# A change to a kernel

A Trainium2 kernel in raw Bass. Each change is traced through the code before it is run; then its result is given, and at the end why.

## The inputs

From the reference program:

~~~python
D_MODEL = 1024
BATCH = 1
SEQ = 256
DEPTH = 2
GRID_W = 64
CTX_LEN = 256
HEAD_DIM = 64
N_HEADS_A = 8
N_KV_A = 2
N_HEADS_B = 8
N_KV_B = 2
N_HEADS_N = 8
BRANCH_WIDTH = 8 * HEAD_DIM
N_BRANCHES = 3
Q_BLOCK = 128
WINDOW = 128
NA_ROWS = 8
NA_COLS = 16
ROPE_THETA = 10000.0
N_EXPERTS = 16
N_GROUPS = 4
EXPERTS_PER_GROUP = N_EXPERTS // N_GROUPS
TOP_K = 2
D_FF_EXPERT = 512
EPS = 1e-6
NEG_INF = -1e30
ATTN_SCALE = HEAD_DIM ** -0.5
IN_SPLITS = (N_HEADS_A * HEAD_DIM, N_KV_A * HEAD_DIM, N_KV_A * HEAD_DIM,
             N_HEADS_B * HEAD_DIM, N_KV_B * HEAD_DIM, N_KV_B * HEAD_DIM,
             N_HEADS_N * HEAD_DIM, N_HEADS_N * HEAD_DIM, N_HEADS_N * HEAD_DIM,
             N_BRANCHES * D_MODEL)
IN_COLS = sum(IN_SPLITS)
IN_OFFSETS = tuple(int(o) for o in np.cumsum(IN_SPLITS)[:-1])
kernel_name = 'hybrid_dit_parallel_attn_moe'
_drawn_inputs = setup_inputs
def setup_inputs(seed: int = 0) -> dict:
    key = jax.random.key(seed)
    ks = jax.random.split(key, 24)
    def nrm(k, shape, s):
        return jax.random.normal(k, shape, jnp.float32) * s
    return {
        'x': nrm(ks[0], (BATCH, SEQ, D_MODEL), 1.0),
        'c': nrm(ks[1], (BATCH, D_MODEL), 1.0),
        'ctx': nrm(ks[2], (BATCH, CTX_LEN, D_MODEL), 1.0),
        'c_ctx': nrm(ks[3], (D_MODEL,), 1.0),
        'w_mod': nrm(ks[4], (DEPTH, D_MODEL, 6 * D_MODEL), 0.5 * D_MODEL ** -0.5),
        'b_mod': nrm(ks[5], (DEPTH, 6 * D_MODEL), 0.02),
        'norm1': 1.0 + nrm(ks[6], (DEPTH, D_MODEL), 0.1),
        'norm2': 1.0 + nrm(ks[7], (DEPTH, D_MODEL), 0.1),
        'w_in': nrm(ks[8], (DEPTH, D_MODEL, IN_COLS), D_MODEL ** -0.5),
        'q_norm_a': 1.0 + nrm(ks[9], (DEPTH, HEAD_DIM), 0.1),
        'k_norm_a': 1.0 + nrm(ks[10], (DEPTH, HEAD_DIM), 0.1),
        'sink_b': nrm(ks[11], (DEPTH, N_HEADS_B), 1.0),
        'rpb_n': nrm(ks[12], (DEPTH, N_HEADS_N, 2 * NA_ROWS - 1, 2 * NA_COLS - 1), 0.5),
        'w_branch': nrm(ks[13], (DEPTH, N_BRANCHES, BRANCH_WIDTH, D_MODEL), BRANCH_WIDTH ** -0.5),
        'w_out': nrm(ks[14], (DEPTH, D_MODEL, D_MODEL), D_MODEL ** -0.5),
        'w_router': nrm(ks[15], (D_MODEL, N_EXPERTS), D_MODEL ** -0.5),
        'router_bias': nrm(ks[16], (N_EXPERTS,), 0.01),
        'w_e_gate': nrm(ks[17], (DEPTH, N_EXPERTS, D_MODEL, D_FF_EXPERT), D_MODEL ** -0.5),
        'w_e_up': nrm(ks[18], (DEPTH, N_EXPERTS, D_MODEL, D_FF_EXPERT), D_MODEL ** -0.5),
        'w_e_down': nrm(ks[19], (DEPTH, N_EXPERTS, D_FF_EXPERT, D_MODEL), D_FF_EXPERT ** -0.5),
        'final_norm': 1.0 + nrm(ks[20], (D_MODEL,), 0.1),
    }
def setup_inputs(seed=0):
    import zlib
    import numpy as np
    out = dict(_drawn_inputs(seed))
    spreads = {}
    factors = {'q_norm_a': 5.666, 'k_norm_a': 3.109, 'sink_b': 8.0}
    for name, (base, spread) in spreads.items():
        noise = np.random.default_rng([zlib.crc32(name.encode()), seed]).standard_normal(out[name].shape)
        drawn = base * np.exp(spread * noise) if base else spread * noise
        out[name] = jnp.asarray(drawn.astype(out[name].dtype))
    for name, factor in factors.items():
        out[name] = (out[name] * factor).astype(out[name].dtype)
    return out
~~~

## The kernel

This version passes the check below. Parts that the changes do not touch are left out, as marked.

~~~python
from contextlib import ExitStack
import concourse.bass as bass
from concourse import mybir
F32 = mybir.dt.float32
F16 = mybir.dt.float16
BF16 = mybir.dt.bfloat16
I32 = mybir.dt.int32
ALU = mybir.AluOpType
ACT = mybir.ActivationFunctionType
AX = mybir.AxisListType.X
P = 128
D = 1024
KD = D // P
L = 2
SEQ, CTX = 256, 256
NT = (SEQ + CTX) // P
NLAT = SEQ // P
DH = 64
H = 8
NB = 3
BW = H * DH
GRID_W = 64
CW = 512
NE = 16
NBIAS = 4
NPROB = 6
HALF = P // 2
# ... lines 28 to 30 left out
CAP = P
PASS = NE * CAP
# ... lines 33 to 38 stand in the diff
NEG = -1e30
A, B, N = range(NB)
# ... lines 41 to 51 left out
M_BAND = 0
M_COLWIN = M_BAND + NLAT * CW
M_COLS = M_COLWIN + SEQ
# ... lines 55 to 61 left out
    nq = len(queries(l))
# ... lines 63 to 74 left out
def half_mods(l):
    if l == 0:
        return [(0, j, s) for j in range(FIRST, NMOD) for s in range(2)] + [(1, j, s) for j in range(FIRST) for s in range(2)]
    return [(1, j, 0) for j in range(FIRST, NMOD)]
def late_mods(l):
    steps = {}
    for i, (lm, j, _) in enumerate(half_mods(l)):
# ... lines 82 to 88 stand in the diff
    if q < 2:
        return True
    return q % 2 == 0 if l == 0 else q < 2 + HEAVY[l]
def first_row(l, q):
    return sum(CAP if full_rows(l, i) else HALF for i in range(q))
def fulls(n):
    return sum(full_rows(*divmod(i, NE)) for i in range(n))
def y_stores(l, q):
    return sum(1 if full_rows(*divmod(i, NE)) else 2 for i in range(NE * l + q + 1) if i % 2 == q % 2)
def stored_before(l, q):
    return y_stores(l, q) - (1 if full_rows(l, q) else 2)
# ... lines 100 to 106 stand in the diff
    i, nq = 0, len(queries(l))
    for n in range(NB):
        uses.append(((f"wb{n}", l), 1000 + i + 2 * nq - 1))
        for half in range(2):
# ... lines 111 to 116 left out
def plan_units():
    sections, landed, held, place = [], {}, {}, []
    total, last, done = [0] * SLOTS, [None] * SLOTS, [-SLOTS] * SLOTS
    for l in range(L):
        order, late = [], set()
        for key, end in unit_uses(l):
            slot = min(range(SLOTS), key=lambda s: (done[s], s))
# ... lines 124 to 137 left out
def build(nc, t_in, out):
    x, c, ctx_in, c_ctx = t_in["x"], t_in["c"], t_in["ctx"], t_in["c_ctx"]
    sections, landed, held, place = plan_units()
# ... lines 141 to 144 left out
    with ExitStack() as es:
        def sb(name, shape, dt=F32):
            return es.enter_context(nc.sbuf_tensor(name + "_sb", shape, dt))
        def sem(name):
            return es.enter_context(nc.semaphore(name))
        ring = sb("ring", [P, SLOTS, KD, CW])
        X = sb("X", [P, NT, D])
        HT = sb("HT", [P, KD, NT * P])
        QR = sb("QR", [P, NB * 4 * NT * P])
        KR = sb("KR", [P, 6 * D])
        MB = sb("MB", [P, 4 * D])
# ... lines 156 to 162 stand in the diff
        rbias = sb("rbias", [P, NE])
        ssq = sb("ssq", [P, NT])
        rms = sb("rms", [P, NT])
        rstd = sb("rstd", [P, NT])
# ... lines 167 to 169 left out
        cT = sb("cT", [P, KD, 2])
# ... lines 171 to 180 left out
        slot_i = sb("slot_i", [P, 2, NT], I32)
        order = sb("order", [P, NE], I32)
        sp_idx = sb("sp_idx", [P, 1], I32)
# ... lines 184 to 189 stand in the diff
        WR = [ring[:, s] for s in range(SLOTS)]
        wdown = [ring[:, s].rearrange("p a b -> p (a b)").rearrange("p (k n) -> p k n", k=4) for s in range(SLOTS)]
        qT = [QR[:, b * 4 * NT * P:(b + 1) * 4 * NT * P].rearrange("p (j n) -> p j n", j=4) for b in range(NB)]
# ... lines 193 to 198 left out
        modb = MB[:, :].rearrange("p (s a n) -> p s a n", s=2, a=2)
# ... lines 200 to 214 left out
        bias = [WK[:, SEQ * i:SEQ * i + SEQ] for i in range(NBIAS)]
        probs = [MB[:, 520 * i:520 * i + CW + 1] for i in range(NPROB)]
        hn = [WK[:, D * i:D * i + D] for i in range(2)]
        PT = [WK[:, 1024 + 512 * i:1536 + 512 * i].rearrange("p (k q) -> p k q", k=4) for i in range(2)]
        sg = [WK[:, 512 * i:512 * i + 512] for i in range(2)]
        junk = [[MB[:, D * t:D * t + D] for t in range(NT)],
# ... lines 221 to 243 stand in the diff
        hg = [QR[:, D * i:D * i + D] for i in range(2)]
        hgT = [HT[:, 2 * i:2 * i + 2].rearrange("p a (b n) -> p (a b) n", b=4) for i in range(2)]
        esg = QR[:, 4096:4608]
# ... lines 247 to 252 left out
        w_in_slot = [sem(f"w_in_slot{s}") for s in range(SLOTS)]
        tab_in = sem("tab_in")
        const_in = sem("const_in")
# ... lines 256 to 268 stand in the diff
        mod_store = [sem(f"mod_store{i}") for i in range(4)]
        modb_in = sem("modb_in")
# ... lines 271 to 274 left out
        hn_ready = sem("hn_ready")
        h_tr = sem("h_tr")
        h_copied = sem("h_copied")
# ... lines 278 to 288 left out
        bias_ready = sem("bias_ready")
# ... lines 290 to 297 left out
        branch_mm = sem("branch_mm")
# ... lines 299 to 313 left out
        flag_ready = sem("flag_ready")
        hg_in = [sem(f"hg_in{i}") for i in range(2)]
        hg_tr = sem("hg_tr")
# ... lines 317 to 330 left out
        sp = [{n: sem(f"sp{l}_{n}") for n in (
            "onehot", "idx_mm", "idx", "pad", "rows_in", "w_in", "hg_tr", "hgT", "up_mm", "silu", "a", "a_tr", "aT",
            "down_mm", "y", "stored", "step")} for l in range(L)]
        def releases(key):
# ... lines 335 to 341 stand in the diff
            if key[0] == "expert":
                _, l, s = key
                done = (eg_mm, eu_mm, ed_mm)[s % 3]
# ... lines 345 to 351 left out
            if name.startswith("g"):
                n, half = int(name[1]), int(name[2])
# ... lines 354 to 361 left out
        def _(eng):
# ... lines 363 to 418 left out
            for l in range(L):
# ... lines 420 to 441 left out
                eng.wait_ge(flag_ready, l + 1)
                most = eng.value_load(flag[0:1, 0:1], min_val=0, max_val=NT * P)
                with eng.If(most > CAP):
# ... lines 445 to 447 left out
                    with eng.Fori(0, NT - 1) as r:
                        with eng.Fori(0, NE) as e:
                            n = r * NE + e
                            eng.wait_ge(q["onehot"], n + 1)
                            for j in range(3):
                                dst = wdown[2] if j == 2 else WR[j]
                                eng.dma_start(dst, expert_source(l, e, j)).then_inc(q["w_in"], 16)
                    eng.wait_ge(q["w_in"], 48 * NE * (NT - 1))
                    eng.wait_ge(q["stored"], 16 * NE * (NT - 1))
        @block.gpsimd
        def _(eng):
            dma = eng.dma_start
# ... lines 460 to 481 stand in the diff
            dma(wr[:, :, :], t_in["w_router"].rearrange("(k p) e -> p k e", p=P)).then_inc(const_in, 16)
            def load_gout(l, part):
# ... lines 484 to 486 left out
            for l in range(L):
                nq = len(queries(l))
                M0, M = before(att_pairs, l), len(att_pairs(l))
                for i, name in enumerate(("q_norm_a", "k_norm_a")):
                    dma(gq[:, i], t_in[name][l].unsqueeze(0).broadcast_to([P, DH])).then_inc(gq_in, 16)
                if l == 0:
                    eng.wait_ge(const_in, 80)
                eng.wait_ge(nat_copied, NAT[l])
                some = t_in["x"][:, 0:HALF].broadcast_to([first_row(l, NE) // HALF, HALF, D])
                dma(hs_d[l][0:first_row(l, NE)].rearrange("(c p) d -> c p d", p=HALF), some).then_inc(rows_set, 16)
# ... lines 497 to 523 stand in the diff
                    eng.wait_ge(hn_ready, NT * (2 * l + 1) + t + 1)
                    dma(h2_d[l][P * t:P * t + P], h2n[t]).then_inc(h2_store[t % 2], 16)
                eng.wait_ge(x_att, before(out_jobs, l) + 2 * nq)
# ... lines 527 to 536 left out
                def load_rows(q):
                    n = NE * l + q
                    rows = CAP if full_rows(l, q) else HALF
# ... lines 540 to 549 stand in the diff
                        load_rows(q + 3)
                    n = NE * l + q
                    eng.wait_ge(yd_lo, n + 1)
                    eng.wait_ge(yd_hi, fulls(n + 1))
                    if full_rows(l, q):
                        dma(y_d[l][first_row(l, q):first_row(l, q) + CAP], yd[q % 2]).then_inc(y_out[q % 2], 16)
                    else:
                        for half in range(2):
                            rows = slice(first_row(l, q), first_row(l, q) + HALF)
                            dma(y_d[l][rows, CW * half:CW * half + CW],
                                yd[q % 2][HALF * half:HALF * half + HALF, 0:CW]).then_inc(y_out[q % 2], 16)
# ... lines 561 to 570 left out
                with eng.If(most > CAP):
                    q = sp[l]
                    with eng.Fori(0, NT - 1) as r:
                        with eng.Fori(0, NE) as e:
# ... lines 575 to 583 left out
                            dma(y_d[l][bass.ds(row, CAP)], yd[0]).then_inc(q["stored"], 16)
                            eng.wait_ge(q["stored"], 16 * (n + 1))
# ... lines 586 to 588 left out
            dma(modb[:, 0, 0], t_in["final_norm"].unsqueeze(0).broadcast_to([P, D])).then_inc(const_in, 16)
            for t in range(NLAT):
                eng.wait_ge(hn_ready, NT * 3 + NLAT + t + 1)
                dma(out[0, P * t:P * t + P], hn[t % 2]).then_inc(out_store, 16)
            eng.wait_ge(out_store, 16 * NLAT)
        @block.scalar
        def _(eng):
# ... lines 596 to 598 left out
            eng.dma_start(tab[:, :], t_in["tab"]).then_inc(tab_in, 16)
            for t in range(NLAT):
                eng.dma_start(X[:, t], x[0, P * t:P * t + P]).then_inc(x_in, 16)
# ... lines 602 to 609 stand in the diff
                act(squares[t], X[:, t], ACT.Square, accum_out=ssq[:, t:t + 1]).then_inc(sq_done, 1)
                n_norm += 1
                eng.wait_ge(sq_done, n_norm)
                act(rms[:, t:t + 1], ssq[:, t:t + 1], ACT.Sqrt, bias=tab[:, T_EPS:T_EPS + 1], scale=1.0 / D)\
                    .then_inc(rms_done, 1)
            def copy_h(n, t):
                eng.wait_ge(h_tr, n + 1)
# ... lines 617 to 622 stand in the diff
            for l in range(L):
# ... lines 624 to 649 stand in the diff
                    nonlocal n_nat
                    eng.wait_ge(nat_tr, n_nat + 1)
                    src = bank[4 + n_nat % 2][:, :].rearrange("p (j q) -> p j q", j=4)
                    cols = slice(P * t, P * t + P)
                    if u == "kvab":
                        dst = KR[:, 0:1024].rearrange("p (j n) -> p j n", j=2)[:, :, cols]
                        act(dst, src[:, 0:2], ACT.Copy).then_inc(nat_copied, 1)
                    else:
                        dst = kT[N] if u == "kn" else qT["abn".index(u[1])]
                        act(dst[:, :, cols], src, ACT.Copy).then_inc(nat_copied, 1)
# ... lines 660 to 782 left out
                with eng.If(most > CAP):
# ... lines 784 to 786 left out
                    with eng.Fori(0, (NT - 1) * NE) as n:
                        eng.wait_ge(q["hg_tr"], n + 1)
                        for g in range(2):
                            src = bank[6 + g][:, :].rearrange("p (k q) -> p k q", k=4)
                            act(hgT[0][:, 4 * g:4 * g + 4], src, ACT.Copy).then_inc(q["hgT"], 1)
# ... lines 792 to 797 left out
        def _(eng):
            tt, ts, stt = eng.tensor_tensor, eng.tensor_scalar, eng.scalar_tensor_tensor
            steps = [0]
            def link(ins):
# ... lines 802 to 823 stand in the diff
                slot, count = landed["mod", lm, j]
                eng.wait_ge(w_in_slot[slot], count)
                if n >= 4:
                    eng.wait_ge(acc_used, n // 2 - 1)
# ... lines 828 to 831 left out
                stt(a, WR[slot][:, KD - 1], cT[:, KD - 1, strm:strm + 1], a, ALU.mult, ALU.add).then_inc(acc_ready, 1)
            def late_rows(l, m):
                lm, j, first, end = late_mods(l)[m]
# ... lines 835 to 855 stand in the diff
                nonlocal n_norm
                n_norm += 1
                eng.wait_ge(rms_done, n_norm)
                link(eng.reciprocal(rstd[:, t:t + 1], rms[:, t:t + 1]))
            def modulated(t, dst):
                nonlocal n_hn
                s = 0 if t < NLAT else 1
                inverse_root(t)
                if n_hn >= 2:
                    eng.wait_ge(h_tr, n_hn - 1)
# ... lines 866 to 878 stand in the diff
                def heads(v, k):
                    return v.rearrange("p (h d) -> p h d", h=k)
                def normed(pb, k, gain, scale_in_root):
# ... lines 882 to 884 left out
                    if scale_in_root:
                        ts(hss[:, 0:k], hss[:, 0:k], DH * EPS, None, ALU.add).then_inc(hms_done, 1)
                    else:
                        ts(hss[:, 0:k], hss[:, 0:k], 1.0 / DH, EPS, ALU.mult, ALU.add).then_inc(hms_done, 1)
# ... lines 889 to 1026 left out
                eng.wait_ge(merged, before(merge_jobs, l) + len(merge_jobs(l)))
                eng.wait_ge(gout_in, 32 * (2 * l + 1))
                for i, (t, half) in enumerate(out_jobs(l)):
# ... lines 1030 to 1032 left out
                    eng.wait_ge(out_mm, n + 1)
                    made = bank[i % 3][:, :]
                    link(tt(made, made, gout[:, s, cols], ALU.mult))
# ... lines 1036 to 1042 stand in the diff
                    return v.unsqueeze(2).broadcast_to([P, nq, k])
                R = [P, nq, NE]
                sc, sel, key, o1, o2, pos = (v[:, 0:nq] for v in (r_sc, r_sel, r_key, r_o1, r_o2, r_pos))
# ... lines 1046 to 1176 left out
                with eng.If(most > CAP):
# ... lines 1178 to 1180 left out
                    with eng.Fori(0, NT - 1) as r:
                        ts(posm[:, 0:nq], posm[:, 0:nq], -float(CAP), None, ALU.add).then_inc(q["step"], 1)
                        with eng.Fori(0, NE) as e:
# ... lines 1184 to 1198 left out
                            eng.wait_ge(q["stored"], 16 * n + 16)
                eng.wait_ge(gout_in, 32 * (2 * l + 2))
                def add_experts(t):
# ... lines 1202 to 1205 left out
                    link(tt(y0, y0, gout[:, 0 if t < NLAT else 1], ALU.mult))
                    tt(X[:, t], X[:, t], y0, ALU.add).then_inc(x_moe, 1)
                    eng.wait_ge(x_moe, NT * l + t + 1)
# ... lines 1209 to 1219 stand in the diff
            eng.wait_ge(const_in, 96)
            for t in range(NLAT):
                inverse_root(t)
                stt(hn[t], X[:, t], rstd[:, t:t + 1], modb[:, 0, 0], ALU.mult, ALU.mult).then_inc(hn_ready, 1)
        @block.tensor
        def _(eng):
            mm = eng.matmul
            def arrived(key):
                slot, n = landed[key]
                eng.wait_ge(w_in_slot[slot], n)
                return slot
            eng.wait_ge(cT_ready, 1)
            n_h = 0
            def transposes(src, dst, count):
                for k in range(count):
# ... lines 1235 to 1241 stand in the diff
                    eng.wait_ge(h_copied, 2 * (n_h - 1))
                for g in range(2):
                    ins = transposes(src[t % len(src)][:, CW * g:CW * g + CW], bank[4 + 2 * (t % 2) + g], 4)
                ins.then_inc(h_tr, 1)
# ... lines 1246 to 1280 stand in the diff
                    nonlocal n_nat
                    eng.wait_ge(nat_ready, n_nat + 1)
                    if n_nat - n_nat0 >= 2:
                        eng.wait_ge(nat_copied, n_nat - 1)
                    transposes(nat[n_nat % 2], bank[4 + n_nat % 2], 2 if u == "kvab" else 4).then_inc(nat_tr, 1)
                    n_nat += 1
# ... lines 1287 to 1300 stand in the diff
                        vs = sum(x[0] in ("vn", "kvab") for x in past)
# ... lines 1302 to 1307 stand in the diff
                    if j >= 2 and jobs[j - 2][0] != "vn":
                        transpose_nat(jobs[j - 2][0])
                for u, _ in jobs[-2:]:
# ... lines 1311 to 1317 left out
                for s in range(M + 3):
# ... lines 1319 to 1329 left out
                    if 0 <= d < M:
# ... lines 1331 to 1337 left out
                        for k in ks:
                            for side in range(2):
# ... lines 1340 to 1342 left out
                                dst = bank[5 + g % 2][DH * side:DH * side + DH, P * j:P * j + P]
# ... lines 1344 to 1346 left out
                    if 0 <= d < M:
                        b, t, j = pairs[d]
                        p = M0 + d
                        ks = range(0, NT) if t < NLAT else range(NLAT, NT)
                        eng.wait_ge(pt_copied, 2 * p)
                        for side in range(2):
                            eng.wait_ge(p_norm, 2 * p + side + 1)
                            for k in ks:
                                ins = mm(bank[3 + side][:, P * k:P * k + P],
                                         probs[(2 * p + side) % NPROB][:, P * k:P * k + P], ident,
                                         start=True, stop=True, is_transpose=True)
                            ins.then_inc(pt_tr, 1)
# ... lines 1359 to 1371 stand in the diff
                for i, (n, half, t) in enumerate(merge_jobs(l)):
                    i += before(merge_jobs, l)
# ... lines 1374 to 1383 left out
                    ins.then_inc(branch_mm, 1)
                    done = i - before(merge_jobs, l)
                    if done >= 2 and done % 2 == 0 and done <= halves:
                        row_sums(done // 2 - 1)
                if halves == len(merge_jobs(l)):
                    row_sums(halves // 2 - 1)
# ... lines 1390 to 1396 stand in the diff
                        ins = transposes(Y[:, t, CW * g:CW * g + CW], bank[4 + 2 * (t % 2) + g], 4)
                    ins.then_inc(y_tr, 1)
                def router(t):
                    eng.wait_ge(h_copied, 2 * (NT * (2 * l + 1) + t + 1))
# ... lines 1401 to 1404 left out
                for i, (t, half) in enumerate(out_jobs(l)):
                    slot = arrived((f"wo{half}", l))
                    eng.wait_ge(y_copied, 2 * (NT * l + t + 1))
                    if i >= 3:
                        eng.wait_ge(x_att, before(out_jobs, l) + i - 2)
# ... lines 1410 to 1564 left out
    masks = np.zeros((P, M_COLS), mybir.dt.np(BF16))
    tab[:, T_IDENT:T_IDENT + P] = np.eye(P)
    tok = np.arange(SEQ)
    half = DH // 2
# ... lines 1569 to 1573 left out
        rows = slice(P * t, P * t + P)
# ... lines 1575 to 1599 left out
        np.lib.stride_tricks.sliding_window_view(padded, GRID_W, axis=-1)[..., ::-1, :])
    arrays["tab"], arrays["masks"], arrays["tabh"] = tables()
    nc = bacc.Bacc("TRN2", target_bir_lowering=False, num_devices=1)
    t_in = {k: nc.dram_tensor(k, v.shape, mybir.dt.from_np(v.dtype), kind="ExternalInput").ap()
            for k, v in arrays.items()}
# ... lines 1605 to 1607 left out
~~~

## The check

Each version is built for the chip and then run in the instruction-level simulator with its race detector on. The run must end, and the outputs must be finite and agree with the reference within bounds. A version can fail by a data race, a semaphore race, a deadlock, NaN or inf, wrong values, a read of memory that it has not written, or a refusal by the build. The simulator fills memory that was never written with NaN and refuses most reads of bytes that still belong to an earlier tile.

## Change 1, to the kernel above

~~~diff
--- before.py
+++ after.py
@@ -33,6 +33,9 @@
 NMOD = 6 * D // CW
 RING = (0, 1, 3, 4, 2, 5)
 FIRST = 4
+FIRST_ORDER = (0, 2, 1, 3)
+LATE = NMOD - FIRST
+VEC = 3 * 2 * KD
 SLOTS = 6
 UNIT = KD * CW
 EPS = 1e-6
@@ -82,7 +85,7 @@
         steps.setdefault((lm, j), []).append(i)
     return [(lm, j, i[0], i[-1]) for (lm, j), i in steps.items()]
 def stored(l, j):
-    return NMOD * l + j - FIRST
+    return LATE * l + j - FIRST
 def before(jobs, l):
     return sum(len(jobs(x)) for x in range(l))
 def full_rows(l, q):
@@ -100,7 +103,7 @@
 def out_jobs(l):
     return [(t, half) for t in queries(l) for half in range(2)]
 def unit_uses(l):
-    uses, n = [(("mod", 0, j), j - FIRST) for j in range(FIRST if l == 0 else 0)], 0
+    uses, n = [(("mod", 0, j), i - FIRST) for i, j in enumerate(FIRST_ORDER) if l == 0], 0
     for u, tiles in proj_units(l):
         n += tiles
         uses.append(((u, l), n))
@@ -156,7 +159,7 @@
         WK = sb("WK", [P, 2 * D])
         tab = sb("tab", [P, T_COLS])
         tabh = sb("tabh", [P, H_COLS], F16)
-        masks = sb("masks", [P, M_COLS], BF16)
+        masks = sb("masks", [P, M_COLWIN + GRID_W], BF16)
         wr = sb("wr", [P, KD, NE])
         gq = sb("gq", [P, 2, DH])
         sink = sb("sink", [P, L, H])
@@ -184,6 +187,8 @@
         sp_pad = sb("sp_pad", [P, 1])
         cnt = sb("cnt", [P, 1])
         unit = sb("unit", [P, 3])
+        vec = sb("vec", [P, VEC])
+        modc = sb("modc", [P, L, 2, 2, KD])
         flag = sb("flag", [P, 1], I32)
         bank = [es.enter_context(nc.psum_tensor(f"bank{i}", [P, CW], F32)) for i in range(8)]
         ident = tab[:, T_IDENT:T_IDENT + P]
@@ -221,23 +226,14 @@
                 [WK[:, D * (t % 2):D * (t % 2) + D] for t in range(NT)],
                 [QR[:, 4 * D:5 * D], QR[:, 5 * D:6 * D], KR[:, 0:D], KR[:, D:2 * D]]]
         def bias_row(l, j):
-            if l == 0 and j < FIRST:
-                return QR[0:2, CW * j:CW * j + CW]
-            if l == 1 and j < FIRST:
-                return QR[0:2, 2 * D + CW * j:2 * D + CW * j + CW]
             if j < NMOD - 2:
                 return MB[0:2, D + CW * (j - FIRST):D + CW * (j - FIRST) + CW]
             return QR[0:2, CW * (j - NMOD + 2):CW * (j - NMOD + 2) + CW]
         def mod_out(l, j):
-            if l == 0 and j < FIRST:
-                return KR[0:2, 3 * D + CW * j:3 * D + CW * j + CW] if j < 2 else KR[0:2, CW * j:CW * j + CW]
-            if l == 1 and j < FIRST:
-                return MB[0:2, D + CW * j:D + CW * j + CW]
             return KR[0:2, 5 * D + CW * (j % 2):5 * D + CW * (j % 2) + CW]
-        def norm_row(l, i):
-            if i == 1:
-                return KR[0:2, 4 * D:5 * D]
-            return QR[0:2, D:2 * D] if l else KR[0:2, 2 * D:3 * D]
+        norm_row = KR[0:2, 4 * D:5 * D]
+        vec_rows = KR[0:VEC, 0:P]
+        diag = [WK[:, P * i:P * i + P] for i in range(2)]
         acc = [MB[:, CW * i:CW * i + CW] for i in range(2)] + [WK[:, D + CW * i:D + CW * i + CW] for i in range(2)]
         c_raw = HT[:, 0, 0:2 * KD].rearrange("p (s k) -> p s k", s=2)
         h2n = [QR[:, D * t:D * t + D] for t in range(NT)]
@@ -256,13 +252,15 @@
         x_in = sem("x_in")
         ctx_in_x = sem("ctx_in_x")
         c_in = sem("c_in")
-        bmod_in = sem("bmod_in")
-        late_in = [[sem(f"late_in{l}_{i}") for i in range(3)] for l in range(L)]
+        late_in = [[sem(f"late_in{l}_{i}") for i in range(2)] for l in range(L)]
         acc_ready = sem("acc_ready")
         acc_used = sem("acc_used")
         gq_in = sem("gq_in")
-        row_mm = sem("row_mm")
-        row_copied = sem("row_copied")
+        vec_in = sem("vec_in")
+        vec_tr = sem("vec_tr")
+        vec_ready = sem("vec_ready")
+        mod_col = sem("mod_col")
+        h_mod = sem("h_mod")
         cT_ready = sem("cT_ready")
         mod_mm = sem("mod_mm")
         mod_row = sem("mod_row")
@@ -335,7 +333,7 @@
             if key[0] == "mod":
                 _, l, j = key
                 if l == 0 and j < FIRST:
-                    return mod_mm, 2 * (j + 1)
+                    return mod_mm, FIRST_ORDER.index(j) + 1
                 phase = 1 if l and j >= FIRST else 0
                 return acc_ready, before(half_mods, phase) + 1 + next(
                     end for *block, first, end in late_mods(phase) if block == [l, j])
@@ -460,22 +458,26 @@
             def load_bmod(l, dst, first, done):
                 n = dst.shape[-1]
                 dma(dst, t_in["b_mod"][l, CW * first:CW * first + n].unsqueeze(0).broadcast_to([2, n])).then_inc(done, 16)
-            def load_norm(l, i, done):
-                dma(norm_row(l, i), t_in[("norm1", "norm2")[i]][l].unsqueeze(0).broadcast_to([2, D])).then_inc(done, 16)
+            def load_norm(l, done):
+                dma(norm_row, t_in["norm2"][l].unsqueeze(0).broadcast_to([2, D])).then_inc(done, 16)
             def store_mod(l, j):
-                eng.wait_ge(mod_row, NMOD * l + j + 1)
+                eng.wait_ge(mod_row, stored(l, j) + 1)
                 dma(mod_d[l, :, CW * j:CW * j + CW], mod_out(l, j)).then_inc(mod_store[stored(l, j) % 4], 16)
-            def mod_stored(count):
+            def mod_stored(l):
                 for i in range(4):
-                    eng.wait_ge(mod_store[i], 4 * (count - FIRST))
+                    eng.wait_ge(mod_store[i], 4 * LATE * (l + 1))
             def load_modb(l, first):
                 for s in range(2):
                     for a, part in ((0, first + 1), (1, first)):
                         dma(modb[:, s, a], mod_d[l, s, part * D:(part + 1) * D].unsqueeze(0).broadcast_to([P, D]))\
                             .then_inc(modb_in, 16)
-            load_bmod(0, QR[0:2, 0:2 * D], 0, bmod_in)
-            load_norm(0, 0, bmod_in)
-            dma(masks[:, :], t_in["masks"]).then_inc(const_in, 16)
+            dma(vec_rows[0:2 * KD], t_in["norm1"].rearrange("l (k p) -> (l k) p", p=P)).then_inc(vec_in, 16)
+            for l in range(L):
+                dma(vec_rows[2 * KD * (l + 1):2 * KD * (l + 2)], t_in["b_mod"][l, 0:2 * D].rearrange("(k p) -> k p", p=P))\
+                    .then_inc(vec_in, 16)
+            slot, count = landed["mod", 0, FIRST_ORDER[1]]
+            eng.wait_ge(w_in_slot[slot], count)
+            dma(masks[:, :], t_in["masks"][:, 0:M_COLWIN + GRID_W]).then_inc(const_in, 16)
             dma(tabh[:, :], t_in["tabh"]).then_inc(const_in, 16)
             dma(sink[:, :, :], t_in["sink_b"].unsqueeze(0).broadcast_to([P, L, H])).then_inc(const_in, 16)
             dma(rbias[:, :], t_in["router_bias"].unsqueeze(0).broadcast_to([P, NE])).then_inc(const_in, 16)
@@ -497,27 +499,18 @@
                 for n in range(NLAT * H):
                     i = n % NBIAS
                     eng.wait_ge(bias_in[i], 32 * ((l * NLAT * H + n) // NBIAS + 1))
-                    eng.tensor_tensor(bias[i], bias[i], masks[:, M_COLWIN:M_COLWIN + SEQ],
-                                      ALU.add).then_inc(bias_ready, 1)
+                    rows = bias[i].rearrange("c (i k) -> c i k", i=4)
+                    window = masks[:, M_COLWIN:M_COLWIN + GRID_W].unsqueeze(1).broadcast_to([P, 4, GRID_W])
+                    eng.tensor_tensor(rows, rows, window, ALU.add).then_inc(bias_ready, 1)
                 eng.wait_ge(pv_mm, M0 + M)
                 load_bmod(l, MB[0:2, D:4 * D], FIRST, late_in[l][0])
-                load_norm(l, 1, late_in[l][0])
+                load_norm(l, late_in[l][0])
                 G0 = before(merge_jobs, l)
                 eng.wait_ge(branch_mm, G0 + 2 * nq)
                 load_bmod(l, QR[0:2, 0:D], NMOD - 2, late_in[l][1])
-                if l == 0:
-                    load_norm(1, 0, late_in[0][1])
-                    for j in range(FIRST, NMOD - 1):
-                        store_mod(0, j)
-                    eng.wait_ge(branch_mm, G0 + 4 * nq)
-                    load_bmod(1, QR[0:2, 2 * D:4 * D], 0, late_in[0][2])
-                    store_mod(0, NMOD - 1)
-                    for j in range(FIRST):
-                        store_mod(1, j)
-                else:
-                    for j in range(FIRST, NMOD):
-                        store_mod(1, j)
-                mod_stored(2 * NMOD if l else NMOD + FIRST)
+                for j in range(FIRST, NMOD):
+                    store_mod(l, j)
+                mod_stored(l)
                 load_gout(l, 2)
                 load_modb(l, 3)
                 for t in range(nq):
@@ -540,10 +533,6 @@
                     if q >= 2:
                         eng.wait_ge(hg_tr, n if q == 2 else n - 1)
                     dma(hg[q % 2][0:rows], hs_d[l][first_row(l, q):first_row(l, q) + rows]).then_inc(hg_in[q % 2], 16)
-                if l == 0:
-                    eng.wait_ge(flag_ready, 1)
-                    eng.wait_ge(hg_tr, 2)
-                    load_modb(1, 0)
                 load_rows(2)
                 for q in range(NE):
                     if q + 3 < NE:
@@ -602,8 +591,6 @@
             eng.wait_ge(c_in, 32)
             act(cT[:, :, :].rearrange("p k s -> p s k"), c_raw, ACT.Silu).then_inc(cT_ready, 1)
             eng.wait_ge(x_in, 16 * NLAT)
-            for t in range(NLAT):
-                eng.dma_start(X[:, NLAT + t], ctx_in[0, P * t:P * t + P]).then_inc(ctx_in_x, 16)
             n_norm = 0
             def norm_root(t, squares):
                 nonlocal n_norm
@@ -617,6 +604,15 @@
                 for g in range(2):
                     src = bank[4 + 2 * (t % 2) + g][:, :].rearrange("p (k q) -> p k q", k=4)
                     act(HT[:, 4 * g:4 * g + 4, P * t:P * t + P], src, ACT.Copy).then_inc(h_copied, 1)
+            def modulate_h(n, t):
+                eng.wait_ge(h_tr, n + 1)
+                strm = t // NLAT
+                for k in range(KD):
+                    src = bank[4 + 2 * (t % 2) + k // 4][:, P * (k % 4):P * (k % 4) + P]
+                    ins = act(HT[:, k, P * t:P * t + P], src, ACT.Identity, bias=modc[:, 1, 0, strm, k:k + 1],
+                              scale=modc[:, 1, 1, strm, k:k + 1])
+                    if k % 4 == 3:
+                        ins.then_inc(h_copied, 1)
             n_sq = 0
             n_nat = 0
             n_v = 0
@@ -624,26 +620,30 @@
                 nq = len(queries(l))
                 if l == 0:
                     eng.wait_ge(tab_in, 16)
-                for t in range(NT):
-                    if l == 0 and t == NLAT:
-                        eng.wait_ge(ctx_in_x, 16 * NLAT)
-                    if l:
+                    for s in range(2):
+                        if s:
+                            slot, count = landed["mod", 0, FIRST_ORDER[0]]
+                            eng.wait_ge(w_in_slot[slot], count)
+                            for t in range(NLAT):
+                                eng.dma_start(X[:, NLAT + t], ctx_in[0, P * t:P * t + P]).then_inc(ctx_in_x, 16)
+                            for t in range(NLAT):
+                                copy_h(t, t)
+                            eng.wait_ge(ctx_in_x, 16 * NLAT)
+                        for t in range(NLAT):
+                            norm_root(NLAT * s + t, junk[0])
+                    for t in range(NLAT, NT):
+                        copy_h(t, t)
+                else:
+                    eng.wait_ge(mod_col, 2 * FIRST)
+                    for t in range(NT):
                         eng.wait_ge(x_moe, t + 1)
-                    norm_root(t, junk[2 * l])
-                    if l and t:
-                        copy_h(NT * 2 * l + t - 1, t - 1)
-                if l == 0:
-                    for i in range(2 * FIRST):
-                        j, strm = divmod(i, 2)
-                        part, half = divmod(j, 2)
-                        eng.wait_ge(row_mm, i + 1)
-                        act(modb[:, strm, 1 - part, CW * half:CW * half + CW], bank[4 + i % 4][:, :], ACT.Copy)\
-                            .then_inc(row_copied, 1)
-                for t in range(NT - 1 if l else 0, NT):
-                    copy_h(NT * 2 * l + t, t)
+                        norm_root(t, junk[2])
+                        if t:
+                            modulate_h(NT * 2 + t - 1, t - 1)
+                    modulate_h(NT * 2 + NT - 1, NT - 1)
                 if l:
                     for i in range(4):
-                        eng.wait_ge(mod_store[i], 4 * NMOD)
+                        eng.wait_ge(mod_store[i], 4 * LATE)
                 jobs = proj_jobs(l)
                 late = []
                 def copy_nat(u, t):
@@ -802,22 +802,33 @@
                 ins.then_inc(dve_step, 1)
                 steps[0] += 1
                 eng.wait_ge(dve_step, steps[0])
-            def finish_row(l, j, row):
+            def finish_row(j, row):
                 part, half = divmod(j, 2)
-                if part in (1, 4):
-                    gain = norm_row(l, part // 4)[:, CW * half:CW * half + CW]
+                if part == 4:
                     link(row)
-                    stt(mod_out(l, j), mod_out(l, j), 1.0, gain, ALU.add, ALU.mult).then_inc(mod_row, 1)
+                    stt(mod_out(0, j), mod_out(0, j), 1.0, norm_row[:, CW * half:CW * half + CW], ALU.add, ALU.mult)\
+                        .then_inc(mod_row, 1)
                 else:
                     row.then_inc(mod_row, 1)
-            def first_row_of(j):
-                if j == 0:
-                    eng.wait_ge(bmod_in, 32)
-                eng.wait_ge(mod_mm, 2 * (j + 1))
-                row = mod_out(0, j)
-                made = [bank[j][HALF * side:HALF * side + 2, :] for side in range(2)]
-                link(tt(row, made[1], bias_row(0, j), ALU.add))
-                finish_row(0, j, tt(row, row, made[0], ALU.add))
+            def columns_of(l, j, sums):
+                part, half = divmod(j, 2)
+                both = [P, 2, KD // 2]
+                at = 2 * KD * (l + 1) + KD * part + KD // 2 * half
+                dst = modc[:, l, part, :, KD // 2 * half:KD // 2 * (half + 1)]
+                b = vec[:, at:at + KD // 2].unsqueeze(1).broadcast_to(both)
+                made = tt(dst, sums[:, 0:KD].rearrange("p (c s) -> p s c", s=2), b, ALU.add)
+                if part:
+                    link(made)
+                    at = KD * l + KD // 2 * half
+                    gain = vec[:, at:at + KD // 2].unsqueeze(1).broadcast_to(both)
+                    made = stt(dst, dst, 1.0, gain, ALU.add, ALU.mult)
+                made.then_inc(mod_col, 1)
+            def modulated_in_place(strm, ks):
+                eng.wait_ge(h_copied, 2 * NLAT * (strm + 1))
+                for k in ks:
+                    h = HT[:, k, NLAT * P * strm:NLAT * P * (strm + 1)]
+                    ts(h, h, modc[:, 0, 1, strm, k:k + 1], modc[:, 0, 0, strm, k:k + 1], ALU.mult, ALU.add)\
+                        .then_inc(h_mod, 1)
             def half_mod(l, i):
                 lm, j, strm = half_mods(l)[i]
                 n = before(half_mods, l) + i
@@ -835,21 +846,22 @@
                 if m == 0:
                     eng.wait_ge(late_in[l][0], 32)
                 if j == NMOD - 2:
-                    eng.wait_ge(late_in[l][1], 16 if l else 32)
-                if l == 0 and (lm, j) == (1, 0):
-                    eng.wait_ge(late_in[l][2], 16)
+                    eng.wait_ge(late_in[l][1], 16)
                 pair = (before(half_mods, l) + end) // 2
                 eng.wait_ge(acc_used, pair + 1)
-                if lm == l and j >= FIRST + 2:
+                if j < FIRST:
+                    columns_of(lm, j, bank[6 + pair % 2])
+                    return
+                if j >= FIRST + 2:
                     last_use = stored(lm, j - 2)
                     eng.wait_ge(mod_store[last_use % 4], 16 * (last_use // 4 + 1))
                 sums = [bank[6 + pair % 2][HALF * side:HALF * side + 2, :] for side in range(2)]
                 row = mod_out(lm, j)
                 if first < end:
                     link(tt(row, sums[1], bias_row(lm, j), ALU.add))
-                    finish_row(lm, j, tt(row, row, sums[0], ALU.add))
+                    finish_row(j, tt(row, row, sums[0], ALU.add))
                 else:
-                    finish_row(lm, j, tt(row, sums[end % 2], bias_row(lm, j), ALU.add))
+                    finish_row(j, tt(row, sums[end % 2], bias_row(lm, j), ALU.add))
             n_hn = 0
             n_norm = 0
             def inverse_root(t):
@@ -866,13 +878,26 @@
                 link(stt(dst, X[:, t], rstd[:, t:t + 1], modb[:, s, 0], ALU.mult, ALU.mult))
                 tt(dst, dst, modb[:, s, 1], ALU.add).then_inc(hn_ready, 1)
                 n_hn += 1
+            def scaled(t):
+                nonlocal n_hn
+                inverse_root(t)
+                if n_hn >= 2:
+                    eng.wait_ge(h_tr, n_hn - 1)
+                ts(diag[t % 2], ident, rstd[:, t:t + 1], None, ALU.mult).then_inc(hn_ready, 1)
+                n_hn += 1
             n_hsq, n_nat = 0, 0
-            for j in range(FIRST):
-                first_row_of(j)
-            for t in range(NT):
-                eng.wait_ge(row_copied, 2 * FIRST - 1 + t // NLAT)
-                modulated(t, hn[t % 2])
-            eng.wait_ge(tab_in, 16)
+            eng.wait_ge(vec_tr, 1)
+            eng.tensor_copy(vec[:, :], bank[4][:, 0:VEC]).then_inc(vec_ready, 1)
+            eng.wait_ge(vec_ready, 1)
+            for strm in range(2):
+                for t in range(NLAT):
+                    scaled(NLAT * strm + t)
+                for i in range(2 * strm, 2 * strm + 2):
+                    eng.wait_ge(mod_mm, i + 1)
+                    columns_of(0, FIRST_ORDER[i], bank[FIRST_ORDER[i]])
+                eng.wait_ge(mod_col, 2 * strm + 2)
+                modulated_in_place(0, range(KD // 2 * strm, KD // 2 * (strm + 1)))
+            modulated_in_place(1, range(KD))
             for l in range(L):
                 nq = len(queries(l))
                 eng.wait_ge(gq_in, 32 * (l + 1))
@@ -1036,7 +1061,7 @@
                     tt(X[:, t, cols], X[:, t, cols], made, ALU.add).then_inc(x_att, 1)
                     if half == 1:
                         if t == 0:
-                            eng.wait_ge(modb_in, 64 * (2 * l + 1))
+                            eng.wait_ge(modb_in, 64 * (l + 1))
                         modulated(t, h2n[t])
                 eng.wait_ge(x_att, before(out_jobs, l) + 2 * nq)
                 def bc(v, k):
@@ -1209,11 +1234,9 @@
                 if l == 0:
                     for t in range(NT):
                         add_experts(t)
-                        if t == 1:
-                            eng.wait_ge(modb_in, 64 * 2)
                         if t:
-                            modulated(t - 1, hn[(t - 1) % 2])
-                    modulated(NT - 1, hn[(NT - 1) % 2])
+                            scaled(t - 1)
+                    scaled(NT - 1)
                 else:
                     for t in range(NLAT):
                         add_experts(t)
@@ -1235,7 +1258,17 @@
                     ins = mm(dst[:, P * k:P * k + P], src[:, P * k:P * k + P], ident,
                              start=True, stop=True, is_transpose=True)
                 return ins
-            def transpose_h(t, src=hn):
+            def transpose_x(t):
+                nonlocal n_h
+                eng.wait_ge(hn_ready, n_h + 1)
+                if n_h >= 2 and t >= 2:
+                    eng.wait_ge(h_copied, 2 * (n_h - 1))
+                for k in range(KD):
+                    ins = mm(bank[4 + 2 * (t % 2) + k // 4][:, P * (k % 4):P * (k % 4) + P], X[:, t, P * k:P * k + P],
+                             diag[t % 2], start=True, stop=True)
+                ins.then_inc(h_tr, 1)
+                n_h += 1
+            def transpose_h(t, src):
                 nonlocal n_h
                 eng.wait_ge(hn_ready, n_h + 1)
                 if n_h >= 2 and t >= 2:
@@ -1246,35 +1279,30 @@
                 n_h += 1
             def modulation(j):
                 slot = arrived(("mod", 0, j))
-                for k in range(KD // 2):
-                    for side in range(2):
-                        ins = mm(bank[j][HALF * side:HALF * side + 2, :], cT[:, KD // 2 * side + k, :],
-                                 WR[slot][:, KD // 2 * side + k], start=(k == 0), stop=(k == KD // 2 - 1))
-                        if k == KD // 2 - 1:
-                            ins.then_inc(mod_mm, 1)
-            def spread_row(j):
-                eng.wait_ge(mod_row, j + 1)
-                for strm in range(2):
-                    i = 2 * j + strm
-                    if i >= 4:
-                        eng.wait_ge(row_copied, i - 3)
-                    mm(bank[4 + i % 4][:, :], ident[0:2, strm:strm + 1].broadcast_to([2, P]), mod_out(0, j),
-                       start=True, stop=True).then_inc(row_mm, 1)
-            for j in range(FIRST):
-                modulation(j)
-                if j == 0:
-                    eng.wait_ge(tab_in, 16)
-                else:
-                    spread_row(j - 1)
-            spread_row(FIRST - 1)
-            eng.wait_ge(row_copied, 2 * FIRST)
+                for c in range(KD // 2):
+                    for k in range(KD):
+                        ins = mm(bank[j][:, 2 * c:2 * c + 2], WR[slot][:, k, P * c:P * c + P], cT[:, k, :],
+                                 start=(k == 0), stop=(k == KD - 1))
+                ins.then_inc(mod_mm, 1)
+            eng.wait_ge(tab_in, 16)
+            eng.wait_ge(vec_in, 48)
+            mm(bank[4][:, 0:VEC], vec_rows, ident[0:VEC, 0:VEC], start=True, stop=True, is_transpose=True).then_inc(vec_tr, 1)
+            modulation(FIRST_ORDER[0])
+            eng.wait_ge(vec_ready, 1)
+            transpose_x(0)
+            transpose_x(1)
+            modulation(FIRST_ORDER[1])
+            modulation(FIRST_ORDER[2])
+            transpose_x(2)
+            transpose_x(3)
+            modulation(FIRST_ORDER[3])
             n_nat, n_v, n_all_att = 0, 0, 0
             for l in range(L):
                 nq = len(queries(l))
                 if l:
                     eng.wait_ge(yd_lo, NE * l)
                     eng.wait_ge(yd_hi, fulls(NE * l))
-                transpose_h(0)
+                    transpose_x(0)
                 jobs = proj_jobs(l)
                 n_nat0, n_v0 = n_nat, n_v
                 def transpose_nat(u):
@@ -1287,14 +1315,13 @@
                 for j, (u, t) in enumerate(jobs):
                     slot = arrived((u, l))
                     if j < NT:
-                        if j == 1:
-                            transpose_h(1)
-                        if j == 2:
-                            transpose_h(2)
-                            transpose_h(3)
-                        eng.wait_ge(h_copied, 2 * (NT * 2 * l + t + 1))
-                        if l == 0:
-                            eng.wait_ge(mod_row, FIRST)
+                        if l and j == 1:
+                            transpose_x(1)
+                        if l and j == 2:
+                            transpose_x(2)
+                            transpose_x(3)
+                        if l == 0 and t == 0:
+                            eng.wait_ge(mod_col, FIRST)
                     if j >= 4:
                         past = jobs[:j - 3]
                         nats = sum(x[0] != "vn" for x in past)
@@ -1302,6 +1329,10 @@
                         eng.wait_ge(nat_ready, n_nat0 + nats)
                         eng.wait_ge(v_used, n_v0 + vs)
                     for k in range(KD):
+                        if l == 0 and j < NT:
+                            eng.wait_ge(h_mod, KD * (t // NLAT) + k + 1)
+                        if l and j < NT and k % 4 == 0:
+                            eng.wait_ge(h_copied, 2 * (NT * 2 + t) + k // 4 + 1)
                         ins = mm(bank[j % 4][:, :], HT[:, k, P * t:P * t + P], WR[slot][:, k],
                                  start=(k == 0), stop=(k == KD - 1))
                     ins.then_inc(proj_mm, 1)
@@ -1359,13 +1390,23 @@
                 eng.wait_ge(o_copied, (M0 + M) // (H // 2))
                 def row_sums(pair):
                     n = before(half_mods, l) + 2 * pair
+                    dst = bank[6 + n // 2 % 2]
                     eng.wait_ge(acc_ready, n + 2)
                     if pair >= 2:
-                        done = sum(end // 2 <= pair - 2 for _, _, _, end in late_mods(l))
-                        eng.wait_ge(mod_row, before(late_mods, l) + FIRST + done)
+                        done = [j < FIRST for _, j, _, end in late_mods(l) if end // 2 <= pair - 2]
+                        eng.wait_ge(mod_row, LATE * l + done.count(False))
+                        if done.count(True):
+                            eng.wait_ge(mod_col, FIRST + done.count(True))
+                    if half_mods(l)[2 * pair][1] < FIRST:
+                        for side in range(2):
+                            for c in range(KD // 2):
+                                ins = mm(dst[:, 2 * c + side:2 * c + side + 1], acc[(n + side) % 4][:, P * c:P * c + P],
+                                         unit[:, 1:2], start=True, stop=True)
+                        ins.then_inc(acc_used, 1)
+                        return
                     for side in range(2):
                         strm = half_mods(l)[2 * pair + side][2]
-                        ins = mm(bank[6 + n // 2 % 2][HALF * side:HALF * side + 2, :], unit[:, 1 - strm:3 - strm],
+                        ins = mm(dst[HALF * side:HALF * side + 2, :], unit[:, 1 - strm:3 - strm],
                                  acc[(n + side) % 4], start=True, stop=True)
                     ins.then_inc(acc_used, 1)
                 halves = len(half_mods(l))
@@ -1390,7 +1431,8 @@
                 for t in range(nq):
                     eng.wait_ge(merged, before(merge_jobs, l) + len(merge_jobs(l)) - nq + t + 1)
                     if t == 1:
-                        eng.wait_ge(mod_row, 2 * NMOD if l else NMOD + FIRST)
+                        eng.wait_ge(mod_row, LATE * (l + 1))
+                        eng.wait_ge(mod_col, 2 * FIRST)
                     if t >= 2:
                         eng.wait_ge(y_copied, 2 * (NT * l + t - 1))
                     for g in range(2):
~~~

### Trace

1. The diff, in order.
- Constants: `FIRST_ORDER`, `LATE`=8, `VEC`=48. `stored` is rescaled and `unit_uses` reordered.
- SBUF: `masks` shrinks to 1088 columns; `vec` [P,48] and `modc` [P,2,2,2,8] are new.
- Views: `bias_row` and `mod_out` lose the early cases; `norm_row` becomes a single view; `vec_rows`, `diag` appear.
- Semaphores: five out (`bmod_in`, `row_mm`, `row_copied`, two `late_in`), five in (`vec_in`, `vec_tr`, `vec_ready`, `mod_col`, `h_mod`).
- GpSimd: vector loads, delayed masks load, four-row bias window, `mod_stored(l)`, no layer-1 early stores or modb load.
- ScalarE: new first-norm order, `modulate_h`.
- VectorE: `columns_of`, `modulated_in_place`, `scaled`.
- TensorE: `transpose_x`, column-form `modulation`, column form in `row_sums`, new waits.

2. Space. `masks` loses 192·2 = 384 bytes; `vec` adds 192 and `modc` 256. Net growth is 64 bytes per partition before padding. The total cannot be formed because buffers are left out. The number of semaphores does not change.

3. Vector table. `vec_rows` is KR[0:48, 0:128]. Rows 0-15 take norm1, 16-31 b_mod[0], 32-47 b_mod[1]; three DMAs meet `vec_in` 48. The transpose has input [48,128], identity [48,48] and output [128,48] in bank 4. VectorE waits `vec_tr`, copies, and waits `vec_ready` itself. TensorE waits `vec_ready` before `transpose_x(0)` overwrites bank 4. Closed.

4. Column modulation. For j, c the output is `bank[j][:, 2c:2c+2]`, K=128, M=128, N=2. Does each start flag damage finished columns? The Trainium skill's PSUM page says the first matmul clears bits over the bank, not data, and these groups run one after another. Finished sums survive.
`columns_of(0,2,...)`: part 1, half 0, at=16+8=24, the scale bias rows; gain at=0. For l=1, part 1, half 1: at=32+8+4=44, gain 8+4=12. The rearrangement "(c s) -> s c" gives [P,2,4], matching `dst`. One PSUM input per VectorE instruction. Legal.

5. First-norm schedule. VectorE needs `rms_done` 1,2, writes diag 0,1, then `mod_mm` 1,2 for j=0,2. `modc` k=0..3 is complete when `mod_col` is 2. `modulated_in_place(0, 0..3)` waits `h_copied` 4, which ScalarE supplies after `h_tr` 1,2. ScalarE then loads and norms the context tiles. `scaled(2)` waits `rms_done` 3 and `h_tr` 1.
TensorE issues modulations 0, 2, 1 before `transpose_x(2)`, so no increment VectorE needs lies behind its own wait. `transpose_x(2)` waits `h_copied` 2 and `transpose_x(3)` waits 4, covering banks 4-5 and 6-7. The fourth modulation follows, then `mod_mm` 4. No cycle.
Is `ident` loaded when VectorE reads it, with its `tab_in` wait removed? TensorE waits `tab_in` before the transpose that gives `vec_tr`, on which VectorE waits. Ordered.

6. Projection. Job 0 waits `mod_col` 4, which frees banks 0-3. `h_mod` runs 1..8 for stream 0 and 9..16 for stream 1; the wait is 8(t//2)+k+1. Taking the first four jobs as tiles 0..3, tile 2 waits on `h_mod` 9..16, behind `h_copied` 8, before the first natural transpose rewrites bank 4. In layer 1, tile t group k//4 waits 2(8+t)+k//4+1, matching the increments of `modulate_h`. Closed.

7. Late modulation sums. Layer 0 has 16 halves for (0, 4..11) and 8 for (1, 0..3): pairs 0..11. Pairs 8..11 take the column form. `unit[:, 1:2]` is the common one column of the slices `1-strm:3-strm`; column 2c+side matches stream s. `row_sums(9)` waits for pairs up to 7, i.e. `mod_row` 8. `row_sums(11)` waits `mod_col` 4+2=6. The Y transpose at t=1 waits `mod_col` 8 before rewriting banks 6-7. The banks are protected.

8. Stores. `stored(0,11)` = 7, so `store_mod(0, 11)` waits `mod_row` 8. Each `mod_store` semaphore gets two stores per layer, so `4 * LATE * (l + 1)` = 32 is exact for l=0. The waits agree with the DMAs counted.

9. What else did the old `mod_stored(NMOD + FIRST)` order? It waited for the stores of the layer-1 rows, the last results of pairs 8..11. Those stores are gone, and `mod_stored(0)` now waits only for pairs up to 7. GpSimd then runs `load_gout(0, 2)` and `load_modb(0, 3)`. `modb` is all of MB, and `modb[:, 0, 0]` is MB[:, 0:1024]. The first two `acc` buffers are MB[:, 0:512] and MB[:, 512:1024].

10. Can pair 10 still be using them? `row_sums(10)` has n=20 and reads `acc[20 % 4]` and `acc[21 % 4]`: acc[0] and acc[1], both in MB. On TensorE it follows `row_sums(9)`, which itself needs `mod_row` 8. So these reads always come after the event that frees the last layer-0 store. GpSimd needs that event plus store completion, nothing from pairs 9..11. Its printed `branch_mm` wait is only G0+2nq, the first third of the merge jobs. The new `wait_ge(mod_col, 2 * FIRST)` is on ScalarE and TensorE, not on GpSimd.
The modb DMA and the TensorE reads of MB[:, 0:1024] are therefore unordered. The body of `load_gout` (lines 484-486) is left out and would be the only place for another wait; no printed line supplies one.

11. Does time hide it? Each half writes its accumulator through a chain of [128,512] fp32 VectorE operations over eight k, and several halves can remain after `mod_row` 8. The Trainium skill's DMA page puts the fixed cost of a DMA at about 2 µs, so the load can land in the middle of the remaining sums. Ordering is missing whatever the timing. If the bytes are overwritten, layer 1's shift and scale columns would also be wrong.

12. Remaining places. Layer 1 has no column pairs: its last stored row uses the last pair, so `mod_stored(1)` covers MB there. `diag` lies inside the old `hn` area and keeps the `hn_ready` and `h_tr` counts. The bias window [P,4,64] repeats 64 mask columns, consistent with GRID_W=64; the mask table is left out.

13. Weighing. The first expected failure is the layer-0 `load_modb(0, 3)` into MB against the accumulators of the layer-1 modulation, whose old ordering went with the removed stores. It is a missing order on every schedule by the printed lines; wrong values are a consequence. The forecast is a data race, with the unseen `load_gout` body and the small space growth as remaining doubt.

Verdict before the run: it fails with a data race (chance of passing: 13 in 100).

### Result

The version failed with a data race.

~~~text
RaceCondition: Single-core race (core 0)
WRITE(MB_sb) without proper synchronization with prior op READ(MB_sb) which is PE instruction #1342, but this WRITE is only synchronized with PE instructions through #1317. The current op is SDMA packets on SWDGE queue 0 (qPoolDynamic) engines 0,1,2,3,4,5,6,7,8,9,10,11,12,13,14,15 (#24 on engine 0).
Prior Instruction I-7895 :  PE Matmult wait:S[mod_row]>=7 out=[dt.float32@bank6_set:[[512, 128], [1, 1]]] in=[dt.float32@unit_sb_set+1:[[3, 128], [1, 1]], dt.float32@MB_sb_set:[[4096, 128], [1, 128]]] start_tensor_calc=True stop_tensor_calc=True tile_size=(128, 128) tile_position=(0, 0) 
Current Instruction I-1020 :  PL DMACopy out=[dt.float32@MB_sb_set:[[4096, 128], [1, 1024]]] in=[dt.float32@mod_d_set+4096:[[0, 128], [1, 1024]]] queue=qPoolDynamic mode=Copy oob_is_err=True cce_op=AluOpType.bypass single_packet=False ant_dge_precooked=False  update:S[modb_in]+=16
~~~

## Trying a fix

Steps 9 and 10 found it. The message's read, which waits for `mod_row` 7 and uses bank 6, belongs to `row_sums(8)`, two pairs before step 10's example; the write is the first DMA of `load_modb(0, 3)`. GpSimd needs `mod_col` 8, which follows the reads of pair 11.

~~~diff
--- before.py
+++ after.py
@@ -512,4 +512,5 @@
                     store_mod(l, j)
                 mod_stored(l)
+                eng.wait_ge(mod_col, 2 * FIRST)
                 load_gout(l, 2)
                 load_modb(l, 3)
~~~

Pair 11 raises `mod_col` to 8 only after VectorE has waited `acc_used` 12, so every layer-0 read of `acc` precedes the loads. In layer 1 the count is already 8 and `mod_stored(1)` covers the rows. No deadlock is expected: the old code waited for stores of those same results. No space or semaphore is added. The remaining risk is a second fault in left-out lines that this early race hid. Chance of passing: 80 in 100.

The patched version passed the check.

The run confirms that the race is gone and that nothing it hid fails the check; the patched version was not run on a chip. The patch cures the fault. In layer 0 it orders somewhat more than the loads into `MB` need. A count of 7 would do for them, since it follows the reads of pair 10, and pair 11 reads only `acc[2]` and `acc[3]`, which lie in `WK`. The wait also includes VectorE's column work after the reads, and `load_gout(0, 2)`, whose body is left out, now waits as well. That overlap is given up; the column form stays whole.

## Why change 1 failed

The deciding rule is the message's: a write must be ordered after earlier reads of its bytes. The Trainium skill's overview calls unsynchronised access to the same memory a real hazard, and the code ordered nothing here, so a chip could read overwritten sums (not run).

Before the change, `mod_stored(NMOD + FIRST)` waited for twelve stores. The last needed `mod_row` 16, hence the sums of pair 11.

The trace in hindsight. The forecast was right. Steps 9 and 10 decided it. One detail of step 5 is out of order: ScalarE issues the DMAs of the context tiles before `copy_h(t, t)` for tiles 0 and 1, and only their norms come after. Nothing in the forecast rests on it.

Step 10 tested pair 10 and wrote "nothing from pairs 9..11"; pair 8 is equally unordered. `mod_row` 8 requires only `acc_used` 8, i.e. pairs 0 to 7.

The doubt about the left-out `load_gout` body is settled: no wait there protected the load. The space doubt is settled as well, since the build completed. The pass of the patched version bears out, for the simulator, the schedule, vector table and bank traces of steps 3 to 7. Step 11's timing was an estimate and did not carry the finding.

To carry over. When a change removes or weakens a wait, list what that wait also ordered, and check that each later write into a shared buffer is still ordered, directly or through other waits, after every earlier access of the bytes it writes.
